# A change to a kernel

A Trainium2 kernel in raw Bass. Each change is traced through the code before it is run; then its result is given, and at the end why.

## The inputs

From the reference program:

~~~python
D_MODEL = 1024
BATCH = 1
SEQ = 256
DEPTH = 2
CHUNK = 64
N_BRANCH = 3
POOL_GROUPS = 4
POOL_GW = 128
POOL_W = POOL_GROUPS * POOL_GW
POOL_WINDOWS = (2, 4, 8, 16)
ML_HEADS = 4
ML_DH = 128
ML_W = ML_HEADS * ML_DH
CONV_W = 4
FOX_HEADS = 8
FOX_DH = 64
FOX_W = FOX_HEADS * FOX_DH
Q_BLOCK = 128
D_FF = 2816
N_EXPERTS = 8
TOP_K = 2
D_FF_EXPERT = 3584
MOE_BLOCK = 128
NORM_EPS = 1e-6
IN_SIZES = (POOL_W, ML_W, ML_W, ML_W, ML_W, ML_HEADS, ML_HEADS, FOX_W, FOX_W, FOX_W, FOX_HEADS, N_BRANCH * D_MODEL)
IN_W = sum(IN_SIZES)
N_DENSE = (DEPTH + 1) // 2
N_MOE = DEPTH // 2
DEPTH_2 = 1
HEAD_DIM = 64
RWKV_HEADS = 6
RWKV_W = RWKV_HEADS * HEAD_DIM
D_DECAY_LORA = 64
D_AAA_LORA = 64
D_GATE_LORA = 128
RWKV_SPLITS = (RWKV_W, RWKV_W, RWKV_W, D_DECAY_LORA, D_AAA_LORA, D_GATE_LORA)
RWKV_COLS = sum(RWKV_SPLITS)
GN_EPS = 64e-5
NSA_Q_HEADS = 6
NSA_KV_GROUPS = 2
NSA_Q_PER_KV = NSA_Q_HEADS // NSA_KV_GROUPS
NSA_W = NSA_Q_HEADS * HEAD_DIM
NSA_N_BRANCH = 3
CMP_LEN = 32
def setup_inputs(seed=0):
    out = dict(first_inputs(seed))
    for name, value in second_inputs(seed + 1).items():
        if name != "x":
            out[name + "_2"] = value
    return out
def setup_inputs(seed=0):
    import zlib
    import numpy as np
    out = dict(_drawn_inputs(seed))
    spreads = {}
    factors = {'ml_b_i': 64.0,
     'post_mix_norm_2': 3.577,
     'pre_ffn_norm_2': 3.566,
     'post_ffn_norm_2': 18.462,
     'rw_k_k_2': 27.071,
     'rw_k_a_2': 4.239,
     'rw_gn_w_2': 4.492,
     'rw_gn_b_2': 5.612,
     'cmp_pe_k_2': 64.0,
     'cmp_pe_v_2': 8.0,
     's5_lam_re_2': 64.0,
     's5_lam_im_2': 26.096,
     's5_log_dt_2': 27.136,
     's5_b_re_2': 37.088,
     's5_b_im_2': 36.808,
     's5_c_re_2': 35.6,
     's5_c_im_2': 36.2,
     'conv_b_2': 3.63,
     'ple_norm_2': 35.787}
    for name, (base, spread) in spreads.items():
        noise = np.random.default_rng([zlib.crc32(name.encode()), seed]).standard_normal(out[name].shape)
        drawn = base * np.exp(spread * noise) if base else spread * noise
        out[name] = __import__('jax').numpy.asarray(drawn.astype(out[name].dtype))
    for name, factor in factors.items():
        out[name] = (out[name] * factor).astype(out[name].dtype)
    return out
~~~

## The kernel

This version passes the check below. Parts that the changes do not touch are left out, as marked.

~~~python
from contextlib import ExitStack
import numpy as np
import concourse.bass as bass
from concourse import mybir
F32 = mybir.dt.float32
I32 = mybir.dt.int32
ALU = mybir.AluOpType
ACT = mybir.ActivationFunctionType
AX = mybir.AxisListType
P = 128
T = 256
TT = T // P
D = 1024
# ... lines 14 to 21 left out
FOX_HEADS, FOX_DH = 8, 64
# ... lines 23 to 25 left out
N_EXPERTS, D_FFE = 8, 3584
RW_HEADS, HD, RW_W = 6, 64, 384
# ... lines 28 to 38 left out
        self.sem, self.n = sem, 0
    def on(self, ins, by=1):
        ins.then_inc(self.sem, by)
        self.n += by
        return ins
# ... lines 44 to 46 left out
    def step(self, ins, signal=None):
# ... lines 48 to 52 left out
class Machine:
# ... lines 54 to 57 left out
        sem = lambda name: ctx.enter_context(nc.semaphore(name))
# ... lines 59 to 75 left out
        self.bank = [ctx.enter_context(nc.psum_tensor(f"bank{i}", [P, 512], F32)) for i in range(8)]
# ... lines 77 to 111 left out
        _, kt, n = self.plan[i]
# ... lines 113 to 131 left out
    def mm(self, pe, out, lhsT, rhs, start, stop, signal=None, **kw):
        ins = pe.matmul(out, lhsT, rhs, start=start, stop=stop, **kw)
        if signal is not None:
            signal.on(ins)
        elif self.owed:
            ins.then_inc(self.slabs_used, self.owed)
            self.used += self.owed
            self.owed = 0
        return ins
    def settle(self, pe, signal):
        pe.wait_ge(signal.sem, signal.n)
        if self.owed:
            pe.sem_inc(self.slabs_used, self.owed)
            self.used += self.owed
            self.owed = 0
# ... lines 147 to 149 left out
FOX_FIRST = (("gate", "br"),) * 8
# ... lines 151 to 230 left out
    m.xT = m.sb("xT", [P, KD, T])
    m.hT = m.sb("hT", [P, KD, T])
    m.ident = m.sb("ident", [P, P])
# ... lines 234 to 242 left out
    m.quarter = m.sb("quarter", [P, T])
# ... lines 244 to 375 left out
def par(m, name, at=0, j=0, n=1):
    t, r = m.at[(name, at)]
    return m.param[:, t, r + j:r + j + n]
def rmsnorm(m, src, dst, name, l=0, tmp=None, add_to=None, tiles=KD, width=D, extra=None):
    nc = m.nc
    with ExitStack() as ctx:
# ... lines 382 to 384 left out
        with nc.Block() as block:
            @block.scalar
            def _(act):
                act.activation(sq[:], src, ACT.Square).then_inc(sq_ready.sem, 1)
                act.wait_ge(sum_ready.sem, 1)
                act.activation(rstd[:], m.bank[7][:, 0:T // 4], ACT.Sqrt, scale=1.0 / width, bias=m.eps[:, 0:1]).then_inc(root_ready.sem, 1)
            @block.tensor
            def _(pe):
                pe.wait_ge(sq_ready.sem, 1)
                for k in range(tiles):
                    for j in range(4):
                        m.mm(pe, m.bank[7][32 * j:32 * j + 32, 0:T // 4], m.ones[:, 0:32], sq[:, k, 64 * j:64 * j + 64], k == 0,
# ... lines 397 to 400 left out
            def _(v):
# ... lines 402 to 404 left out
                k_.step(v.tensor_tensor(wide[:].rearrange("p (j n) -> p j n", j=4), m.quarter[:].rearrange("p (j n) -> p j n", j=4),
                                        rstd[:].rearrange("p (j n) -> p j n", j=1).broadcast_to([P, 4, T // 4]), ALU.mult), wide_ready)
                v.wait_ge(spread.sem, 1)
                for k in range(tiles):
                    to = dst[:, k, :] if add_to is None else sq[:, k, :]
                    ins = v.scalar_tensor_tensor(out=to, in0=src[:, k, :], scalar=par(m, name, l, k), in1=m.bank[6][:, 0:T],
# ... lines 411 to 415 left out
                extra(m, block)
            @block.sync
# ... lines 418 to 423 stand in the diff
    for k in range(tiles):
        for j in range(4):
            m.mm(pe, m.bank[7][32 * j:32 * j + 32, 0:T // 4], m.ones[:, 0:32], sq[:, k, 64 * j:64 * j + 64], k == 0,
                 k == tiles - 1, signal if k == tiles - 1 and j == 3 else None)
def widen(m, v, wide, rstd):
    four = lambda x: x.rearrange("p (j n) -> p j n", j=4)
    return v.tensor_tensor(four(wide), four(m.quarter[:]), rstd.rearrange("p (j n) -> p j n", j=1)
                           .broadcast_to([P, 4, T // 4]), ALU.mult)
def projections(m, jobs, evacuate, vector_extra=None, extra=None):
# ... lines 433 to 438 left out
    with nc.Block() as block:
        @block.tensor
        def _(pe):
            for i, (j, q, key, rhs, kt, outs, last) in enumerate(pairs):
# ... lines 443 to 445 left out
                for h, (c, n) in enumerate(outs):
                    for k in range(kt):
                        end = h == len(outs) - 1 and k == kt - 1
                        m.mm(pe, m.bank[i % 4][0:n, h * T:(h + 1) * T], w[:, k, c:c + n], rhs[:, k, :],
# ... lines 450 to 452 left out
            m.settle(pe, pair_ready)
# ... lines 454 to 466 left out
def first_projections(m, l, jobs, put, small_loads):
    nc = m.nc
    pairs = [(key, q, last) for key in jobs for q, last in ((0, False), (2, True))]
    with ExitStack() as ctx:
        xg = m.kept[:]
        rstd, wide = m.sb("norm_rstd", [P, T // 4], ctx=ctx), m.sb("norm_wide", [P, T], ctx=ctx)
        r = m.sb("norm_r", [P, T], ctx=ctx)
        sq_ready, xg_ready, sum_ready, root_ready, wide_ready, spread, r_ready, pair_ready, pair_out, vchain = m.signals(10)
# ... lines 475 to 480 stand in the diff
                        pe.wait_ge(pair_out.sem, i - 3)
                    for h in range(2):
                        for k in range(KD):
                            if l == 0 and i == 0 and h == 0:
                                pe.wait_ge(xg_ready.sem, k + 1)
                            m.mm(pe, m.bank[i % 4][:, h * T:(h + 1) * T], w[:, k, (q + h) * P:(q + h + 1) * P], xg[:, k, :],
# ... lines 487 to 496 left out
                m.settle(pe, pair_ready)
            @block.scalar
            def _(act):
                for h in range(0 if l else 2):
                    act.activation(m.hT[:, 4 * h:4 * h + 4, :], m.xT[:, 4 * h:4 * h + 4, :], ACT.Square).then_inc(sq_ready.sem, 1)
                act.wait_ge(sum_ready.sem, 1)
                act.activation(rstd[:], m.bank[7][:, 0:T // 4], ACT.Sqrt, scale=1.0 / D, bias=m.eps[:, 0:1]).then_inc(root_ready.sem, 1)
# ... lines 504 to 506 left out
            def _(v):
                k_ = Engine(v, vchain.sem)
                for k in range(0 if l else KD):
                    v.tensor_scalar(xg[:, k, :], m.xT[:, k, :], par(m, "mix_norm_g", l, k), None, ALU.mult).then_inc(xg_ready.sem, 1)
# ... lines 511 to 531 left out
def token_major(m, jobs):
    nc = m.nc
    ready, out = m.signals(2)
    with nc.Block() as block:
        @block.tensor
        def _(pe):
            i = 0
            for key, dst, c0, n in jobs:
                w = m.slab(pe, key)
                for t in range(TT):
                    if i >= 4:
                        pe.wait_ge(out.sem, i - 3)
                    for k in range(KD):
                        m.mm(pe, m.bank[i % 4][:, 0:n], m.hT[:, k, t * P:(t + 1) * P], w[:, k, c0:c0 + n], k == 0,
# ... lines 546 to 563 left out
class Filler:
# ... lines 565 to 571 left out
    def make(self, pe):
        m, i = self.m, self.made - self.made0
        kind, n = self.units[self.made]
        bank = m.bank[6 + i % 2]
        if i >= 2:
            pe.wait_ge(self.out.sem, i - 1)
        if kind == "fxv":
            w = m.slab(pe, (self.l, "fxv"))
            for k in range(KD):
                m.mm(pe, bank[:], m.hT[:, k, n * P:(n + 1) * P], w[:, k, :], k == 0, k == KD - 1,
                     self.ready if k == KD - 1 else None)
            last = n == 1
        elif kind == "br":
            b, h, c = n // 8, n // 4 % 2, n % 4
            w = m.slab(pe, (self.l, "br", b, h))
            for k in range(4):
                m.mm(pe, bank[:, 0:T], w[:, k, c * P:(c + 1) * P], self.ys[b][:, k, :], k == 0, k == 3,
                     self.ready if k == 3 else None)
            last = c == 3
        else:
            c = n % 4
            w = m.slab(pe, (self.l, "fxk") if kind == "fxk" else (self.l, "gate", n // 4 % 3, n // 12))
            for k in range(KD):
                m.mm(pe, bank[:, 0:T], w[:, k, c * P:(c + 1) * P], m.hT[:, k, :], k == 0, k == KD - 1,
                     self.ready if k == KD - 1 else None)
            last = c == 3
        if last:
            m.done_with_slab()
        self.made += 1
# ... lines 601 to 603 left out
        bank = self.m.bank[6 + i % 2]
# ... lines 605 to 629 left out
        fill = Filler(m, l, fk, fv, logits, (y_pool, y_ml), br)
# ... lines 631 to 665 left out
def local_mixers(m, l, u, cs, dT, wgrp, wsm, y_pool, raw, qk, mv, mo, fq, gi, gf, ff):
    nc = m.nc
    with ExitStack() as ctx:
# ... lines 669 to 675 left out
        with nc.Block() as block:
# ... lines 677 to 709 left out
            def _(act):
# ... lines 711 to 717 left out
                act.activation(ex[0:4, 0, :], ab[0:4, 0, :], ACT.Exp, scale=-1.0).then_inc(exp_ready.sem, 1)
                act.activation(ex[0:8, 1, :], ab[0:8, 1, :], ACT.Exp, scale=-1.0).then_inc(exp_ready.sem, 1)
# ... lines 720 to 728 left out
                for i in range(2):
                    act.wait_ge(pair_ready.sem, i + 3)
                    act.activation(fq[:, 2 * i:2 * i + 2, :], m.bank[(7, 0)[i]][:].rearrange("p (c n) -> p c n", c=2), ACT.Copy,
                                   scale=FOX_DH ** -0.5)
# ... lines 733 to 790 left out
def mlstm(m, l, ctx, qk, mv, mo, gi, gf, y_ml, fill):
# ... lines 792 to 805 left out
    with nc.Block() as block:
# ... lines 807 to 851 left out
        def _(act):
            def weights(i):
                b = i % 2
                act.wait_ge(e_ready.sem, i + 1)
                act.activation(floor[:, b, :], m.bank[0 + b][:, T:2 * T], ACT.Exp, scale=-1.0).then_inc(floor_ready.sem, 1)
# ... lines 857 to 863 left out
            for i in range(ML_HEADS):
# ... lines 865 to 869 left out
                act.activation(sq[:, b, :], h[:, b, :], ACT.Square).then_inc(sq_ready.sem, 1)
# ... lines 871 to 881 left out
        def _(pe):
# ... lines 883 to 888 left out
            def scores(i):
                b = i % 2
                if i >= 2:
                    pe.wait_ge(head_out.sem, i - 1)
                pe.matmul(m.bank[0 + b][:, 0:T], m.onehot[0:4, i, :], M[:], start=True, stop=True)
                pe.matmul(m.bank[0 + b][:, T:2 * T], m.onehot[0:4, i, :], FM[:], start=True, stop=True).then_inc(bc_ready.sem, 1)
                pe.matmul(m.bank[2 + b][:, 0:T], qk[:, 4 + i, 0:P], qk[:, i, :], start=True, stop=True)
                pe.matmul(m.bank[2 + b][:, T:384], qk[:, 4 + i, P:T], qk[:, i, P:T], start=True, stop=True).then_inc(qk_ready.sem, 1)
            scores(0)
            scores(1)
            fill.make(pe)
            for i in range(ML_HEADS):
# ... lines 901 to 907 left out
                fill.make(pe)
                fill.make(pe)
                pe.wait_ge(sq_ready.sem, i + 1)
                pe.matmul(m.bank[b][:, 0:T], m.ones[:], sq[:, b, :], start=True, stop=True).then_inc(ms_ready.sem, 1)
                fill.make(pe)
                if i + 1 < ML_HEADS:
                    fill.make(pe)
                if i + 2 < ML_HEADS:
                    scores(i + 2)
# ... lines 917 to 920 left out
def attention(m, name, ctx, heads, put, fill=None, early=None):
    nc = m.nc
    n = len(heads)
    S = m.sb(f"S_{name}", [P, 2, 384], ctx=ctx)
# ... lines 925 to 928 left out
    sc_ready, vchain, s_ready, max_ready, x_ready, p_ready, pt_ready, pt_out, o_ready, o_out = m.signals(10)
    if fill:
        fill.start()
    if early:
        early.start()
    share = [len(FOX_FIRST[i] + FOX_SECOND[i]) for i in range(FOX_HEADS)]
    with nc.Block() as block:
        @block.tensor
        def _(pe):
            def scores(i):
                q, k = heads[i]["q"], heads[i]["k"]
                b, hp, kp = i % 2, heads[i]["half"] * 64, heads[i]["kw"] * 64
                assert hp == kp
                if i >= 2:
                    pe.wait_ge(s_ready.sem, i - 1)
                row = heads[i].get("row")
                for t, (c, s) in enumerate(((0, P), (P, T))):
                    ins = pe.matmul(m.bank[b][:, c:c + s], q[0][hp:hp + 64, q[1], t * P:(t + 1) * P],
                                    k[0][kp:kp + 64, k[1], 0:s], start=True, stop=row is None)
                    if row is not None:
                        ins = pe.matmul(m.bank[b][:, c:c + s], row[0], row[1][:, 0:s], start=False, stop=True)
                ins.then_inc(sc_ready.sem, 1)
            for _ in FOX_LEAD if fill else ():
                fill.make(pe)
# ... lines 953 to 962 stand in the diff
                pe.transpose(m.bank[2 + b][:, 0:P], X[:, b, 0:P], m.ident[:])
                pe.transpose(m.bank[2 + b][:, P:T], X[:, b, P:T], m.ident[:])
                pe.transpose(m.bank[2 + b][:, T:384], X[:, b, T:384], m.ident[:]).then_inc(pt_ready.sem, 1)
                for _ in FOX_SECOND[i] if fill else ():
                    fill.make(pe)
# ... lines 968 to 970 left out
                if i >= 4 and i % 2 == 0:
                    pe.wait_ge(o_out.sem, i // 2 - 1)
# ... lines 973 to 978 stand in the diff
            def soften(i):
                b = i % 2
                v.wait_ge(sc_ready.sem, i + 1)
# ... lines 982 to 988 left out
            for i in range(n):
# ... lines 990 to 1000 left out
                if early and i == n - 1:
                    early.gated(v, k, slice(2, 4))
# ... lines 1003 to 1005 left out
        if early:
            @block.gpsimd
            def _(g):
                early.weigh(g)
        @block.scalar
        def _(act):
# ... lines 1012 to 1024 left out
            for j in range(share[n - 1] if fill else 0):
                fill.move(act)
                if early and j < 3:
                    early.gate(act, j)
# ... lines 1029 to 1067 left out
def merge(m, l, ctx, y_fox, gates, br, router):
# ... lines 1069 to 1071 left out
    added, sq_done, xg_done, sums_ready, part_out, tok_ready, root_ready, turned = m.signals(8)
    part_sums = m.sb(f"part_sums_{l}", [P, T], ctx=ctx) if router else None
    with m.nc.Block() as block:
        @block.tensor
        def _(pe):
# ... lines 1077 to 1114 left out
            else:
                sums(3)
                pe.wait_ge(added.sem, 2)
# ... lines 1118 to 1127 left out
        def _(act):
# ... lines 1129 to 1133 left out
            for q in range(4):
                act.wait_ge(added.sem, q + 1)
                act.activation(squares[:, 2 * q:2 * q + 2, :], m.xT[:, 2 * q:2 * q + 2, :], ACT.Square).then_inc(sq_done.sem, 1)
            if router:
                act.wait_ge(tok_ready.sem, 1)
                act.activation(router.r, m.bank[1][:, 0:32].rearrange("p (t n) -> p t n", t=TT)[:, :, N_EXPERTS], ACT.Sqrt,
                               scale=1.0 / D, bias=m.eps[:, 0:1]).then_inc(root_ready.sem, 1)
# ... lines 1141 to 1145 left out
        def _(v):
# ... lines 1147 to 1163 left out
            for q in range(4):
                v.wait_ge(pair_ready.sem, q + 1)
                ins = v.tensor_tensor(m.xT[:, 2 * q:2 * q + 2, :], m.xT[:, 2 * q:2 * q + 2, :],
                                      m.bank[4 + q][:].rearrange("p (c n) -> p c n", c=2), ALU.add)
                k.step(ins, added)
                for c in (2 * q, 2 * q + 1):
                    to = m.hT if router else m.kept
                    v.tensor_scalar(to[:, c, :], m.xT[:, c, :], par(m, "ffn_norm_g", l, c), None, ALU.mult)\
                        .then_inc(xg_done.sem, 1)
            if router:
# ... lines 1174 to 1177 left out
                for t in range(TT):
                    ins = v.scalar_tensor_tensor(out=router.lg[:, t, :], in0=m.bank[1][:, 16 * t:16 * t + N_EXPERTS],
# ... lines 1180 to 1182 left out
        def _(sp):
            if router:
                sp.dma_start(router.w[:, :, 0:N_EXPERTS], m.a["moe_w_router"][0].rearrange("(k p) e -> p k e", p=P))\
# ... lines 1186 to 1189 left out
def embed(m, pe, i, bank, signal=None):
    w = m.slab(pe, ("2", "ple"))
    for h in range(2):
        for k in range(PLE // P):
            m.mm(pe, m.bank[bank][:, h * T:(h + 1) * T], w[:, k, (2 * i + h) * P:(2 * i + h + 1) * P], m.ple_T[:, k, :],
                 k == 0, k == PLE // P - 1, signal if h == 1 and k == PLE // P - 1 else None)
def gated_ffn(m, name, norm, l, keys, act_tile, act_tile_v, tail, extra_bufs, post=None, extra=None):
# ... lines 1197 to 1200 left out
    with ExitStack() as ctx:
# ... lines 1202 to 1210 left out
        with nc.Block() as block:
            @block.tensor
            def _(pe):
                slab = lambda which, f: m.slab(pe, (keys[which], f // 4 * 512))
                def down(f):
                    pe.wait_ge(act_ready.sem, f + 1)
                    w = slab(2, f)
                    for c in range(KD):
                        signal = down_done if c == KD - 1 else tail_ready if f == nf - 1 and c % 2 else None
                        m.mm(pe, m.bank[4 + c // 2][:, (c % 2) * T:(c % 2 + 1) * T], w[:, f % 4, c * P:(c + 1) * P],
                             act[:, f % 4, :], f == 0 and c % 2 == 0, f == nf - 1, signal, skip_group_check=True)
# ... lines 1222 to 1229 stand in the diff
                    if f == RAW_BLOCKS:
                        pe.wait_ge(h_ready.sem, KD)
                    for h in range(2):
                        w = slab(h, f)
                        for k in range(KD):
                            if post and f == 0 and h == 0:
                                pe.wait_ge(xg_ready.sem, k + 1)
                            m.mm(pe, m.bank[f % 4][:, h * T:(h + 1) * T], w[:, k, (f % 4) * P:(f % 4 + 1) * P],
# ... lines 1238 to 1248 left out
                    if post and f == nf - 1:
                        pe.wait_ge(act_ready.sem, nf - 2)
                        pe.wait_ge(m.load_in[4], 16)
                        for k in range(PLE // P):
                            for t in range(TT):
                                ins = pe.transpose(m.bank[3][:, k * T + t * P:k * T + (t + 1) * P],
                                                   m.ple_in[:, t, k * P:(k + 1) * P], m.ident[:])
# ... lines 1256 to 1259 left out
                if post:
                    pe.wait_ge(p_in.sem, 1)
                    embed(m, pe, 0, 2)
                    for q in range(4):
                        pe.wait_ge(last_sq.sem, q + 1)
                        for c in (2 * q, 2 * q + 1):
                            for j in range(4):
                                m.mm(pe, m.bank[0][32 * j:32 * j + 32, 0:T // 4], m.ones[:, 0:32], xg[:, c, 64 * j:64 * j + 64],
# ... lines 1268 to 1274 left out
                m.settle(pe, down_done)
            @block.scalar
            def _(act_e):
                k = Engine(act_e, achain.sem)
                root = lambda n: act_e.activation(rstd[:], m.bank[7][:, 0:T // 4], ACT.Sqrt, scale=1.0 / D,
# ... lines 1280 to 1282 left out
                for c in range(KD if post else 0):
                    act_e.wait_ge(x_ready.sem, c // 2 + 1)
                    act_e.activation(xg[:, c, :], m.xT[:, c, :], ACT.Copy, scale=par(m, norm, l, c)).then_inc(xg_ready.sem, 1)
                    act_e.activation(m.hT[:, c, :], m.xT[:, c, :], ACT.Square).then_inc(sq_ready.sem, 1)
# ... lines 1287 to 1292 left out
                for q in range(0 if post else 4):
                    act_e.wait_ge(h_out.sem, q + 1)
                    act_e.activation(m.hT[:, 2 * q:2 * q + 2, :], m.xT[:, 2 * q:2 * q + 2, :], ACT.Square)
# ... lines 1296 to 1450 left out
        self.selT = sb("selT", [P, GRP, T])
# ... lines 1452 to 1455 left out
        self.ye = sb("ye", [P, GRP, T])
# ... lines 1457 to 1461 left out
class Prepared:
# ... lines 1463 to 1536 left out
    def vector(self, v, part):
# ... lines 1538 to 1541 left out
        if part == 0:
            v.tensor_copy(LR, par(m, "s5_lam_re_2", 0, 0, NT))
            k.step(v.tensor_copy(LI, par(m, "s5_lam_im_2", 0, 0, NT)))
# ... lines 1545 to 1591 left out
class Routes:
    def __init__(self, m, x, ctx):
# ... lines 1594 to 1598 left out
        self.diag = x.selT[:, 0:TT, 0:P]
    def start(self):
        self.vchain, self.gchain, self.consts, self.mask_ready, self.pos_ready, self.e_ready, self.top_ready, self.h_out, \
            self.first_sel, self.diag_ready, self.rb_ready, self.rb_out = self.m.signals(12)
# ... lines 1603 to 1609 stand in the diff
    w_in, some_ready, pair_ready, sig_ready, hid_ready, down_done, step_added, steps_ready = m.signals(8)
    index_ready, token_ready, pchain = m.signals(3)
    picked, brought = (Signal(x) for x in m.fetch)
# ... lines 1613 to 1621 left out
    with nc.Block() as block:
        @block.tensor
        def _(pe):
            def locate(e):
                pe.wait_ge(token_ready.sem, 1)
                pe.wait_ge(sel_ready.sem, e)
                for t in range(TT):
                    m.mm(pe, m.bank[4][:, 0:CAP], x.token[:, t, :], x.sel[:, t, :], t == 0, t == TT - 1,
                         gath if t == TT - 1 else None)
            def gather(e):
                for g in range(GRP):
                    for t in range(TT):
                        for cg in range(4):
                            end = g == GRP - 1 and t == TT - 1 and cg == 3
                            m.mm(pe, m.bank[4 + g // 2][32 * cg:32 * cg + 32, (g % 2) * T:(g % 2 + 1) * T],
                                 x.sel[:, t, 32 * g:32 * g + 32], x.h_tok[:, t, cg * T:(cg + 1) * T], t == 0 and g % 2 == 0,
                                 t == TT - 1, gath if end else None, skip_group_check=True)
            def expand(key, e, w, banks, ready, q0=0, q1=KD // 2):
                nb = waves(e)[w][1]
                for q in range(q0, q1):
                    s = m.slab(pe, (key, e, w, q))
                    for kk in range(2):
                        k = 2 * q + kk
                        for g in range(GRP):
                            for cg in range(4):
                                end = k == KD - 1 and g == GRP - 1 and cg == 3
                                m.mm(pe, banks[g][32 * cg:32 * cg + 32, 0:32 * nb], x.he[:, e % 2, g, k, :],
                                     chunk(s[:, kk, :], cg, nb), k == 0, k == KD - 1, ready if end else None,
                                     skip_group_check=True)
                    m.done_with_slab()
            def contract(e, w):
                nb = waves(e)[w][1]
                for b in range(nb):
                    s = m.slab(pe, ("ed", e, w, b // 4))
                    for g in range(GRP):
                        for cg in range(4):
                            first, last = w == 0 and b == 0, w == 1 and b == nb - 1
                            end = last and g == GRP - 1 and cg == 3
                            m.mm(pe, DN[g // 2][32 * cg:32 * cg + 32, (g % 2) * T:(g % 2 + 1) * T], x.actT[w][:, g, b, :],
                                 s[:, b % 4, cg * T:(cg + 1) * T], first and g % 2 == 0, last, d_done if end else None,
# ... lines 1662 to 1664 left out
            def bring():
                pe.wait_ge(weighed.sem, 2)
                for t in range(TT):
                    for c in range(KD):
                        ins = pe.transpose(SC[c // 2][:, c % 2 * T + t * P:c % 2 * T + (t + 1) * P],
# ... lines 1670 to 1676 stand in the diff
                    for g in range(GRP):
# ... lines 1678 to 1684 stand in the diff
                    e = (n % 2) * 4 + j
                    m.mm(pe, DN[j // 2][:, (j % 2) * T:(j % 2 + 1) * T], m.onehot[0:8, e, :], x.rowT[:, n // 2, :], True, True,
                         sp_ready if j == 3 else None)
# ... lines 1688 to 1700 left out
            for i, src in enumerate((x.pos, x.g)):
                for t in range(TT):
                    c = i * T + t * P
                    m.mm(pe, m.bank[6][0:8, c:c + P], src[:, t, :], m.ident[:], True, True,
                         rows_ready if i == 1 and t == 1 else None)
            for t in range(TT):
                m.mm(pe, m.bank[7][:, t * P:(t + 1) * P], m.ones[:], rt.diag[:, t, :], True, True, rt.rb_ready if t else None)
            for e in range(N_EXPERTS):
# ... lines 1709 to 1737 left out
                if e + 1 < N_EXPERTS:
                    locate(e + 1)
                if e == LAST:
# ... lines 1741 to 1748 stand in the diff
                    for k in range(KD):
                        ins = pe.matmul(m.bank[b][:, 0:T], w[:, k, :], m.hT[:, k, :], start=k == 0, stop=k == KD - 1)
                ins.then_inc(pair_ready.sem, 1)
                pe.wait_ge(hid_ready.sem, i + 1)
                for q in range(KD):
# ... lines 1754 to 1759 stand in the diff
                act.wait_ge(sp_ready.sem, n + 1)
                for j in range(2):
# ... lines 1762 to 1764 left out
            for q in range(4):
                part = x.h_tok[:, q // 2, :].rearrange("p (c b r) -> p b c r", c=4, r=32)[:, q % 2 * 4:q % 2 * 4 + 4]
                act.activation(part, m.bank[2 + q][:].rearrange("p (b c r) -> p b c r", c=4, r=32), ACT.Copy,
                               scale=router.r[:, q // 2:q // 2 + 1]).then_inc(rt.h_out.sem, 1)
# ... lines 1769 to 1776 left out
            for e in range(N_EXPERTS):
                if e:
                    act.wait_ge(d_done.sem, e)
                    if e >= 2:
                        act.wait_ge(written.sem, 64 * (e - 1))
                    act.activation(x.ye[:, 0:2, :], DN[0][:].rearrange("p (g n) -> p g n", g=2), ACT.Copy).then_inc(ye_ready.sem, 1)
                    act.wait_ge(ye_ready.sem, 2 * e)
                    for cg in range(4):
                        act.dma_start(x.y_rows[(e - 1) * CAP:e * CAP, cg * T:(cg + 1) * T].rearrange("(g r) n -> r g n", r=32),
                                      x.ye[32 * cg:32 * cg + 32]).then_inc(written.sem, 16)
# ... lines 1787 to 1799 left out
            act.wait_ge(d_done.sem, N_EXPERTS)
            act.wait_ge(written.sem, 64 * LAST)
            act.activation(x.ye[:, 0:2, :], DN[0][:].rearrange("p (g n) -> p g n", g=2), ACT.Copy).then_inc(ye_ready.sem, 1)
# ... lines 1803 to 1806 left out
        def _(v):
# ... lines 1808 to 1824 left out
            def combine(e):
                v.wait_ge(d_done.sem, e + 1)
                if e:
                    v.wait_ge(written.sem, 64 * e)
                v.tensor_copy(x.ye[:, 2, :], DN[1][:, 0:T]).then_inc(ye_ready.sem, 1)
# ... lines 1830 to 1832 left out
                for g in range(GRP):
                    ins = v.scalar_tensor_tensor(out=x.selT[:, g, :], in0=x.spread[:, 0, e, :], scalar=x.slot[:, g:g + 1],
# ... lines 1835 to 1856 left out
                k.step(v.scalar_tensor_tensor(out=x.h_tok[:, t, :], in0=x.second, scalar=x.pair_g[:, t, 1:2], in1=x.h_tok[:, t, :],
                                              op0=ALU.mult, op1=ALU.add), weighed)
            def add(n):
# ... lines 1860 to 1866 stand in the diff
                nf = D_FFE // P
                v.memset(x.rank[:], 1.0)
                k.step(v.tensor_scalar(x.active[:], x.count[:], float(CAP), None, ALU.is_gt))
                k.step(v.tensor_tensor_scan(x.rank[:], x.rank[:], x.active[:], 0.0, ALU.mult, ALU.add))
                jn = x.ids[:, 0, 0:N_EXTRA].rearrange("p (j a) -> p j a", a=1).broadcast_to([1, N_EXTRA, N_EXPERTS])
# ... lines 1872 to 1878 left out
                k.step(v.tensor_scalar(x.stepf[:, 3 * N_STEPS:], x.rank[:, N_EXPERTS - 1:], float(nf), 1.0, ALU.mult, ALU.add))
                v.tensor_copy(x.steps[:], x.stepf[:]).then_inc(steps_ready.sem, 1)
                v.tensor_scalar(x.spread[:, 0, N_EXPERTS, :], x.spread[:, 0, N_EXPERTS - 1, :], -1.0, float(2 * CAP - 1),
                                ALU.mult, ALU.add)
                v.tensor_copy(x.spread[:, 1, N_EXPERTS, :], x.spread[:, 1, N_EXPERTS - 1, :])
# ... lines 1884 to 1907 left out
            for t in range(TT):
                v.scalar_tensor_tensor(out=x.g[:, t, :], in0=rt.ex[:, t, :], scalar=d12[:, t, :], in1=mask[:, t, :],
                                       op0=ALU.mult, op1=ALU.mult)
                ins = v.tensor_scalar(rt.diag[:, t, :], m.ident[:], router.r[:, t:t + 1], None, ALU.mult)
            r_.step(ins, rt.diag_ready)
            k.step(v.tensor_reduce(x.diag[:], m.ident[:].rearrange("p (c n) -> p n c", c=4), AX.X, ALU.add))
# ... lines 1914 to 1919 left out
            for e in range(N_EXPERTS):
# ... lines 1921 to 1925 left out
                for w, (b0, nb) in enumerate(waves(e)):
# ... lines 1927 to 1939 left out
                    if w == 0 and e + 1 < N_EXPERTS:
# ... lines 1941 to 1944 left out
                if e + 1 < N_EXPERTS:
# ... lines 1946 to 1948 left out
                if e + 1 < N_EXPERTS:
                    gathered(e + 1)
# ... lines 1951 to 1957 stand in the diff
                v.scalar_tensor_tensor(out=x.some, in0=one(0), scalar=float(CAP), in1=one(1), op0=ALU.is_ge,
                                       op1=ALU.mult).then_inc(some_ready.sem, 1)
# ... lines 1960 to 1965 left out
                v.wait_ge(down_done.sem, i + 1)
                for q in range(4):
# ... lines 1968 to 1973 stand in the diff
            k.step(g.memset(rt.tri[:], 1.0))
            k.step(g.affine_select(out=rt.tri[:], in_=rt.tri[:], compare_op=ALU.is_gt, fill=0.0, base=0,
# ... lines 1976 to 1982 left out
            for i in range(2):
                k.step(g.iota(x.ids[:, i, :], pattern=[[1, N_EXPERTS]], base=1 - i, channel_multiplier=0,
                              allow_small_or_imprecise_dtypes=True))
            k.step(g.memset(x.stepf[:], 0.0))
            k.step(g.memset(x.stepf[:, 0:1], float(N_EXPERTS)))
            k.step(g.memset(x.stepf[:, N_STEPS:N_STEPS + 1], float(N_EXPERTS - 1)))
# ... lines 1989 to 2002 left out
            for e in range(1, N_EXPERTS):
# ... lines 2004 to 2009 left out
            g.wait_ge(he_ready.sem, N_EXPERTS)
# ... lines 2011 to 2018 left out
        def _(sp):
# ... lines 2020 to 2027 left out
            sp.wait_ge(at_ready.sem, half * N_EXPERTS)
            sp.wait_ge(weighed.sem, 2)
            sp.wait_ge(prep.masks_done.sem, 1)
            sp.sem_inc(step_added.sem, 1)
            with sp.Fori(0, count(sp)) as i:
                e = sp.value_load(x.steps[0:1, bass.ds(i + N_STEPS, 1)], min_val=0, max_val=N_EXPERTS - 1)
                f = sp.value_load(x.steps[0:1, bass.ds(i + 2 * N_STEPS, 1)], min_val=0, max_val=D_FFE // P - 1)
                sp.wait_ge(step_added.sem, i + 1)
# ... lines 2036 to 2056 left out
class Second:
# ... lines 2058 to 2094 left out
    def project(self):
# ... lines 2096 to 2099 left out
        xg1, xg, sq1, sq2 = slot(5, 0, KD, T), self.gates[:, 0:KD, :], mixT, rw[:, 0:KD, :]
# ... lines 2101 to 2111 left out
        with ExitStack() as ctx:
# ... lines 2113 to 2123 left out
            xg_ready, xg1_ready, squared, sum_ready, root_ready, rsum_ready, spread, h_done, bc_turned, bc_out = m.signals(10)
            moved = lambda eng, key, n: eng.wait_ge(rota.out.sem, at[key] + n)
            with m.nc.Block() as block:
                @block.tensor
                def _(pe):
# ... lines 2129 to 2158 left out
                    pe.wait_ge(squared.sem, 2)
                    sums(sq1, 7)
                    pe.wait_ge(squared.sem, 4)
# ... lines 2162 to 2186 left out
                    pe.transpose(m.bank[5][:, 0:64], hidT, m.ident[0:64, 0:64]).then_inc(hid_turned.sem, 1)
# ... lines 2188 to 2231 left out
                    for b3 in range(3):
                        b = rota.bank(pe)
                        for j in range(4):
                            h, t = 2 * b3 + j // 2, j % 2
                            ins = pe.transpose(b[0:N_CMP, j * P:(j + 1) * P], S[:, 2 * h + t, 0:N_CMP], m.ident[:])
# ... lines 2237 to 2243 left out
                    m.settle(pe, rota.ready)
                @block.scalar
                def _(act):
                    def copy(dst, n=P, w=T, scale=1.0):
                        b = rota.take(act)
                        rota.out.on(act.activation(dst, b[0:n, 0:w], ACT.Copy, scale=scale))
                    def raw_in(n):
                        if n >= 4:
                            act.wait_ge(shifted.sem, n - 3)
                        copy(raw[:, n % 4, 1:])
# ... lines 2254 to 2261 stand in the diff
                    root_ready.on(act.activation(r2, rsum, ACT.Sqrt, scale=1.0 / D, bias=m.eps[:, 0:1]))
                    act.wait_ge(spread.sem, 1)
                    for h in range(2):
# ... lines 2265 to 2269 left out
                    bc_out.on(act.activation(self.CT[2], m.bank[4][:, T:2 * T].rearrange("p (a n) -> p a n", a=2), ACT.Copy,
                                             scale=-1.0))
# ... lines 2272 to 2280 left out
                    act.activation(t1, kk, ACT.Square).then_inc(sq_ready.sem, 1)
# ... lines 2282 to 2294 left out
                    for j in range(3):
                        copy(q[:, j, :], scale=HD ** -0.5)
# ... lines 2297 to 2304 left out
                    for p in range(3):
                        b = rota.take(act)
                        rota.out.on(act.activation(sw[:, p, :], b[:, 0:T], ACT.Sigmoid, bias=par(m, "rw_w0_2", 0, p)))
                        b = rota.take(act)
                        rota.out.on(act.activation(av[:, p, :], b[:, 0:T], ACT.Sigmoid, bias=par(m, "rw_a0_2", 0, p)))
# ... lines 2310 to 2316 left out
                    act.activation(t1, t1, ACT.Exp, scale=-1.0).then_inc(exps.sem, 1)
# ... lines 2318 to 2331 left out
                def _(v):
                    s = Engine(v, vchain.sem)
                    def shift(j, key, n):
# ... lines 2335 to 2337 left out
                        s.step(v.scalar_tensor_tensor(out=rw[:, j, :], in0=rw[:, j, :], scalar=par(m, "shift_mu_2", 0, j),
                                                      in1=raw[:, b, 1:T + 1], op0=ALU.mult, op1=ALU.add), shifted)
                    for i in range(KD):
                        xg_ready.on(v.tensor_scalar(xg[:, i, :], m.xT[:, i, :], par(m, "final_norm_g", 0, i),
                                                    par(m, "pre_mix_norm_2", 0, i), ALU.mult, ALU.mult))
                    for i in range(KD):
                        xg1_ready.on(v.tensor_scalar(xg1[:, i, :], m.xT[:, i, :], par(m, "final_norm_g", 0, i), None, ALU.mult))
# ... lines 2345 to 2357 left out
                    for i in range(KD):
                        h_done.on(v.tensor_tensor(m.hT[:, i, :], xg[:, i, :], rs[:, 0, :], ALU.mult))
                        if i in (3, 5, 7):
                            j = i // 2 - 1
# ... lines 2362 to 2367 stand in the diff
                    for j in range(3):
                        shift(3 + j, "k", j)
                    for p in range(3):
                        ins = v.tensor_scalar(kk[:, p, :], k[:, p, :], par(m, "rw_k_k_2", 0, p), None, ALU.mult)
# ... lines 2372 to 2380 left out
                    for p in range(3):
                        ins = v.tensor_scalar(t2[:, p, :], av[:, p, :], -1.0, par(m, "rw_k_a_2", 0, p), ALU.add, ALU.mult)
                    s.step(ins)
                    s.step(v.scalar_tensor_tensor(out=k, in0=t2, scalar=1.0, in1=k, op0=ALU.add, op1=ALU.mult))
                    for p in range(3):
                        ins = v.tensor_scalar(bonus[:, p, :], k[:, p, :], par(m, "rw_r_k_2", 0, p), None, ALU.mult)
# ... lines 2387 to 2467 left out
    def attend(self):
# ... lines 2469 to 2485 left out
        with ExitStack() as ctx:
# ... lines 2487 to 2490 left out
            mat_ready, mat_out, turned, turned_out, lm_ready, x_in, p_ready, pp_out, dx_ready, dxt_ready, x_out, xt_out, \
                sc_ready, s_ready, max_ready, e_ready, sm_ready, pt_ready, pt_out, o_ready, o_out, vchain, gchain, late_ready, late_out, late_in, angled, summed = m.signals(28)
# ... lines 2493 to 2498 left out
            with m.nc.Block() as block:
                @block.tensor
                def _(pe):
# ... lines 2502 to 2511 left out
                    def scores(i):
                        h, br = i % NSA_HEADS, i // NSA_HEADS
                        hp = R2[h % 2]
                        key = 2 + br + (0 if h // 3 == h % 2 else 4)
                        if i >= 2:
                            pe.wait_ge(s_ready.sem, i - 1)
                        for t, (c, s) in enumerate(((0, P), (P, T))):
                            ins = pe.matmul(m.bank[i % 2][:, c:c + s], q[hp, h // 2, t * P:(t + 1) * P], kv[hp, key, 0:s],
                                            start=True, stop=True)
                        sc_ready.on(ins)
# ... lines 2522 to 2628 left out
                def _(v):
# ... lines 2630 to 2634 left out
                    def soften(i):
                        b = i % 2
                        v.wait_ge(sc_ready.sem, i + 1)
# ... lines 2638 to 2700 left out
                def _(act):
# ... lines 2702 to 2719 left out
                    for i, (src, dst, t) in enumerate(turns):
                        act.wait_ge(turned.sem, i + 1)
                        turned_out.on(act.activation(dst[:, t, :], m.bank[4 + i % 4][:, 0:RW_W], ACT.Copy,
                                                     scale=-1.0 if src is self.beta else 1.0))
# ... lines 2724 to 2787 left out
    def scan(self):
# ... lines 2789 to 2794 left out
        R = flat_(self.PP).rearrange("p (t n) -> p t n", t=TT)
# ... lines 2796 to 2803 left out
        with ExitStack() as ctx:
# ... lines 2805 to 2817 left out
            with m.nc.Block() as block:
# ... lines 2819 to 3056 left out
                def _(act):
# ... lines 3058 to 3078 left out
                    act.activation(sq, O, ACT.Square).then_inc(sq_ready.sem, 1)
                    act.wait_ge(var_ready.sem, 1)
                    for p in range(3):
                        ins = act.activation(sq[:, p, :], m.bank[2 + p // 2][:, (p % 2) * T:(p % 2 + 1) * T], ACT.Sqrt,
                                             scale=1.0 / HD, bias=m.eps[:, 1:2])
# ... lines 3084 to 3126 left out
def last_norms(m):
    nc, a = m.nc, m.a
    ORDER = (0, 2, 1, 3, 4, 6, 5, 7)
    with ExitStack() as ctx:
# ... lines 3131 to 3135 left out
        with nc.Block() as block:
# ... lines 3137 to 3177 left out
            def _(act):
# ... lines 3179 to 3184 left out
                act.activation(g[:], e[:], ACT.Square).then_inc(sq_ready.sem, 1)
                act.wait_ge(sum_ready.sem, 1)
                act.activation(r2[:], m.bank[7][:, T // 4:T // 2], ACT.Sqrt, scale=1.0 / D, bias=m.eps[:, 0:1]).then_inc(root_ready.sem, 1)
# ... lines 3188 to 3193 left out
            def _(v):
# ... lines 3195 to 3200 left out
                for k in range(KD):
                    k_.step(v.scalar_tensor_tensor(out=sq[:, k, :], in0=m.hT[:, k, :], scalar=par(m, "post_ffn_norm_2", 0, k),
                                                   in1=m.bank[6][:, 0:T], op0=ALU.mult, op1=ALU.mult))
                    v.tensor_tensor(m.xT[:, k, :], m.xT[:, k, :], sq[:, k, :], ALU.add).then_inc(x_ready.sem, 1)
# ... lines 3205 to 3210 left out
                for i, n in enumerate(ORDER):
                    v.wait_ge(sig_ready.sem, i + 1)
                    k_.step(v.tensor_tensor(e[:, n, :], e[:, n, :], g[:, n, :], ALU.mult))
                    v.tensor_tensor(e[:, n, :], e[:, n, :], m.xT[:, n, :], ALU.add).then_inc(out_ready.sem, 1)
# ... lines 3215 to 3268 left out
~~~

## The check

Each version is built for the chip and then run in the instruction-level simulator with its race detector on. The run must end, and the outputs must be finite and agree with the reference within bounds. A version can fail by a data race, a semaphore race, a deadlock, NaN or inf, wrong values, a read of memory that it has not written, or a refusal by the build. The simulator fills memory that was never written with NaN and refuses most reads of bytes that still belong to an earlier tile.

## Change 1, to the kernel above

~~~diff
--- before.py
+++ after.py
@@ -418,6 +418,9 @@
             def _(sp):
                 m.prefetch(sp)
         m.end_block()
+def stay_awake(m, pe, bank, n):
+    for _ in range(n):
+        pe.matmul(m.bank[bank][:, 0:T], m.ident[:], m.quarter[:], start=True, stop=True)
 def compact(x, n):
     return x.rearrange("p (c n) -> p c n", c=1).broadcast_to([P, n, x.shape[1]])
 def quarter_sums(m, pe, sq, tiles, signal):
@@ -475,6 +478,7 @@
         with nc.Block() as block:
             @block.tensor
             def _(pe):
+                stay_awake(m, pe, 5, 3 if l else 4)
                 for i, (key, q, last) in enumerate(pairs):
                     w = m.slab(pe, (l, key))
                     if i >= 4:
@@ -953,10 +957,11 @@
             scores(0)
             for i in range(n):
                 b, hp = i % 2, heads[i]["half"] * 64
-                if i + 1 < n:
-                    scores(i + 1)
-                for _ in FOX_FIRST[i] if fill else ():
-                    fill.make(pe)
+                for j in range(len(FOX_FIRST[i]) + 1 if fill else 1):
+                    if j == (1 if fill and i == 0 else 0) and i + 1 < n:
+                        scores(i + 1)
+                    if j < (len(FOX_FIRST[i]) if fill else 0):
+                        fill.make(pe)
                 pe.wait_ge(p_ready.sem, i + 1)
                 if i >= 2:
                     pe.wait_ge(pt_out.sem, i - 1)
@@ -973,6 +978,8 @@
                 pe.matmul(o[op:op + 64, 0:T], heads[i]["v"][:, 0, :], PT[:, b, 0:T], start=True, stop=True)
                 pe.matmul(o[op:op + 64, P:T], heads[i]["v"][:, 1, :], PT[:, b, T:384], start=False, stop=True,
                           skip_group_check=True).then_inc(o_ready.sem, 1)
+            if early:
+                stay_awake(m, pe, 0, 4)
         @block.vector
         def _(v):
             k = Engine(v, vchain.sem)
@@ -1222,8 +1229,10 @@
                     if f % 4 == 3 or f == nf - 1:
                         m.done_with_slab()
                 if post:
+                    stay_awake(m, pe, 5, 2)
                     pe.wait_ge(wide_ready.sem, 1)
                     spread.on(pe.matmul(m.bank[6][:, 0:T], m.ones[:], wide[:], start=True, stop=True))
+                    stay_awake(m, pe, 5, 4)
                 for f in range(nf):
                     if f >= 4:
                         pe.wait_ge(act_ready.sem, f - 3)
@@ -1603,7 +1612,7 @@
 def experts(m, x, prep, router, rt):
     nc = m.nc
     G, U, DN = m.bank[0:3], m.bank[3:6], m.bank[6:8]
-    SC = [m.bank[i] for i in range(4)]
+    SC, LAST_SC = [m.bank[i] for i in range(4)], [m.bank[i] for i in range(4, 8)]
     chunk = lambda ap, cg, nb: ap.rearrange("p (b c r) -> p c b r", c=4, r=32)[:, cg]
     gath, he_ready, g_ready, sg_ready, u_ready, mul_done, at_ready, d_done, ye_ready, sc_ready, added, sel_ready, selT_ready, \
         rows_ready, rows_out, sp_ready, sp_out, vchain = m.signals(18)
@@ -1670,7 +1679,6 @@
                                            x.h_tok[:, t, c * P:(c + 1) * P], m.ident[:])
                 sc_ready.on(ins)
             def scatter(e):
-                pe.wait_ge(added.sem, 1)
                 pe.wait_ge(ye_ready.sem, 2 * (e + 1))
                 pe.wait_ge(selT_ready.sem, 1)
                 for hf in range(2):
@@ -1678,7 +1686,7 @@
                         for cg in range(4):
                             r = slice(32 * cg, 32 * cg + 32)
                             end = hf == 1 and g == GRP - 1 and cg == 3
-                            m.mm(pe, SC[cg][:, hf * T:(hf + 1) * T], x.ye[r, g, hf * P:(hf + 1) * P], x.selT[r, g, :],
+                            m.mm(pe, LAST_SC[cg][:, hf * T:(hf + 1) * T], x.ye[r, g, hf * P:(hf + 1) * P], x.selT[r, g, :],
                                  g == 0, g == GRP - 1, sc_ready if end else None, skip_group_check=True)
             def spread(n):
                 for j in range(4):
@@ -1741,8 +1749,8 @@
                     bring()
                 pe.wait_ge(at_ready.sem, half * e + half)
                 contract(e, 1)
-            scatter(N_EXPERTS - 1)
-            m.settle(pe, sc_ready)
+            m.settle(pe, d_done)
+            pe.wait_ge(added.sem, 1)
             with pe.Fori(0, count(pe)) as i:
                 pe.wait_ge(w_in.sem, i * 48 + 48)
                 for b, w in ((4, wg), (5, wu)):
@@ -1754,6 +1762,8 @@
                     ins = pe.matmul(m.bank[q // 2][:, (q % 2) * T:(q % 2 + 1) * T], x.wd[:, q * P:(q + 1) * P], x.hidden,
                                     start=True, stop=True)
                 ins.then_inc(down_done.sem, 1)
+            scatter(N_EXPERTS - 1)
+            m.settle(pe, sc_ready)
         @block.scalar
         def _(act):
             def spread_out(n):
@@ -1860,7 +1870,7 @@
                 v.wait_ge(sc_ready.sem, n)
                 for cg in range(4):
                     ins = v.tensor_tensor(m.xT[:, 2 * cg:2 * cg + 2, :], m.xT[:, 2 * cg:2 * cg + 2, :],
-                                          SC[cg][:].rearrange("p (c n) -> p c n", c=2), ALU.add)
+                                          (SC, LAST_SC)[n - 1][cg][:].rearrange("p (c n) -> p c n", c=2), ALU.add)
                 ins.then_inc(added.sem, 1)
             def plan_steps():
                 wide = lambda ap: ap.rearrange("p (a c) -> p a c", a=1).broadcast_to([1, N_EXTRA, N_EXPERTS])
@@ -1951,7 +1961,6 @@
                 if e in (3, 5):
                     prep.vector(v, e // 2 - 1)
             combine(N_EXPERTS - 1)
-            add(2)
             with v.Fori(0, count(v)) as i:
                 c = v.value_load(x.steps[0:1, bass.ds(i, 1)], min_val=0, max_val=N_EXPERTS)
                 one = lambda part: x.spread[:, part, bass.ds(c, 1), :].rearrange("p a n -> p (a n)")
@@ -1968,6 +1977,7 @@
                     ins = v.tensor_tensor(m.xT[:, 2 * q:2 * q + 2, :], m.xT[:, 2 * q:2 * q + 2, :],
                                           m.bank[q][:].rearrange("p (c n) -> p c n", c=2), ALU.add)
                 ins.then_inc(step_added.sem, 1)
+            add(2)
         @block.gpsimd
         def _(g):
             k = Engine(g, rt.gchain.sem)
@@ -2254,8 +2264,9 @@
                     for h in range(2):
                         squared.on(act.activation(sq1[:, 4 * h:4 * h + 4, :], m.xT[:, 4 * h:4 * h + 4, :], ACT.Square))
                     for h in range(2):
-                        act.wait_ge(xg1_ready.sem, 4 * h + 4)
-                        squared.on(act.activation(sq2[:, 4 * h:4 * h + 4, :], xg1[:, 4 * h:4 * h + 4, :], ACT.Square))
+                        for i in range(4 * h, 4 * h + 4):
+                            ins = act.activation(sq2[:, i, :], m.xT[:, i, :], ACT.Square, scale=par(m, "final_norm_g", 0, i))
+                        squared.on(ins)
                     act.wait_ge(sum_ready.sem, 1)
                     root_ready.on(act.activation(r1, m.bank[7][:, 0:T // 4], ACT.Sqrt, scale=1.0 / D, bias=m.eps[:, 0:1]))
                     act.wait_ge(rsum_ready.sem, 1)
@@ -2362,6 +2373,7 @@
                             v.wait_ge(rota.ready.sem, j + 1)
                             rota.out.on(v.tensor_tensor(kv[:, j, :], m.bank[j][:, 0:T], rs[:, 0, :], ALU.mult))
                     v.wait_ge(xg1_ready.sem, KD)
+                    v.wait_ge(squared.sem, 4)
                     v.wait_ge(root_ready.sem, 4)
                     for i in range(KD):
                         v.tensor_tensor(m.xT[:, i, :], xg1[:, i, :], rs[:, 1, :], ALU.mult)
~~~

### Trace

1. Hunks in order.
   - `stay_awake` is a new helper: n fp32 matmuls `m.ident` x `m.quarter` into columns 0:T of one bank.
   - `first_projections`: 3 or 4 of them into bank 5.
   - `attention`: `scores(i+1)` goes after the first filler unit when i is 0. With `early`, 4 dummies go to bank 0 after the head loop.
   - `gated_ffn`, `post`: 2 dummies in bank 5 before the spread and 4 after it.
   - `experts`: `LAST_SC` is banks 4..7. `scatter` drops the `added` wait and writes `LAST_SC`. `settle(d_done)` and the `added` wait come before PE's `Fori`, and `scatter(7)` after it.
   - Vector: `add(2)` reads `LAST_SC` and moves behind its `Fori`.
   - `project`: `sq2` comes from `m.xT` with a scale. Vector gains `wait_ge(squared.sem, 4)`.

2. `stay_awake` operands: both are SBUF fp32 tensors of [P, P] and [P, T]. The output is 256 fp32 columns, half a bank, so the matmul is legal. `m.ident` and `m.quarter` are allocated in the setup. The lines that fill them are left out, so who writes them before layer 0's first block cannot be read here.

3. `first_projections`, bank 5: PE writes pairs to `m.bank[i % 4]`, the root reads bank 7, and the printed lines put no reader on bank 5. Each dummy starts and stops its own group, so it leaves no accumulation open in bank 5. Closed on the printed lines.

4. `attention`, loop rewrite. With filler and i=0, `FOX_FIRST[0]` has 2 units, so j runs 0, 1, 2. j=0 makes a unit; j=1 does `scores(1)` then a unit; j=2 does nothing. For i=3: j=0 does `scores(4)` then a unit, j=1 a unit. At i=7, `i + 1 < n` is false and only units are made. Without filler, `range(1)` gives `scores(i+1)` alone. Counts are unchanged. Can the early unit block `scores(1)`? Unit u waits for `out >= u-1`, that is, for earlier units to be moved by Scalar. Those Scalar lines are left out; nothing printed makes the move of a lead unit depend on head 1.

5. `attention`, bank 0 dummies: bank 0 last held head 6's scores. Vector reads them in `soften(6)`. PE has passed `p_ready >= 8` by then, which follows head 7's softening, later on Vector than head 6's. The read is over, and the write is safe.

6. `gated_ffn`: bank 5 is later used by `down`, for c=2 and 3. There, f=0 and c=2 has start true, which clears the bank's bits by the Trainium skill's page on PSUM; c=3 then overwrites. The dummies leave nothing in the sum, and PE is the only writer. Closed.

7. `experts`, PE side. `settle(d_done)` waits for the full 8 and pays any owed slab credit, which `scatter`'s `mm` calls used to pay. The loop writes banks 4 and 5, whose U data was consumed before `at_ready >= half*8`. It also writes banks 0..3, read by `add(1)`, and `added >= 1` is awaited before the loop. The removed wait is therefore replaced for those banks.

8. `scatter(7)` after the loop writes banks 4..7. Banks 4 and 5 feed the hidden product, and PE waits `hid_ready >= i+1` each trip. Banks 6 and 7 are `DN`, read by the two copies that raise `ye_ready` to 16, which scatter awaits. Each row group cg has its own bank, and for each half g=0 starts and g=2 stops, so the accumulation is right. `sc_ready` reaches 2 (bring 1, scatter 1), matching `add(2)`.

9. Does the delayed scatter meet a rewritten operand? `x.ye` and `x.selT` must survive the loop. Vector's loop writes `x.some` and then the hidden product. The definitions of `x.some` and `x.hidden` are left out, so aliasing is undecided.

10. Vector side, trip count. `x.steps` takes its count from `rank * nf + 1`, so the loop runs at least once whatever the routing. Its last trip does four `v.tensor_tensor(m.xT[...], m.xT[...], bank q, ALU.add)`; only the last carries `then_inc(step_added.sem, 1)`. `add(2)` follows at once, and its only wait is `v.wait_ge(sc_ready.sem, n)` with n=2. It then reads and writes the same four `m.xT` slices.

11. Does `sc_ready >= 2` cover the loop's last adds? After its last `down_done` increment PE leaves the loop and runs `scatter`, waiting on `ye_ready >= 16` and `selT_ready >= 1`, both independent of the last trip's adds. PE does not wait on `step_added`; the printed wait on it is in `sp`, one per trip, and it precedes a load. So the final scatter can finish while Vector's adds of that trip are still running: no semaphore path leads from them to `add(2)`.

12. Does Vector's own order close it? The Trainium skill's VectorE page says the DRAIN does not make a same-engine read-after-write safe and that a semaphore, or one intervening DVE op, removes the stale read seen there. Slice 0 has three adds in between, so stale values on silicon are doubtful; the check, however, runs a race detector. The passing code orders such pairs by semaphore even at a distance: `v.wait_ge(xg1_ready.sem, KD)` is Vector waiting on its own increments before reading `xg1`, and `k.step(ins, added)` stands before the `tensor_scalar` that reads `m.xT` in `merge`.

13. Was the old order covered? `add(2)` stood before the loop. The first loop add waited on `down_done >= 1`, which PE raises after `hid_ready`, raised after work Vector issued later than `add(2)`. Trip i to trip i+1 goes through `step_added`, `sp`, `w_in` and PE. Both had a semaphore path; only the new order lacks one.

14. `project`: `sq2` is now the square of gain times `m.xT`, equal to the square of `xg1`. Scalar still increments `squared` to 4 after its last chunk. The new reads of `m.xT` meet Vector's in-place rewrite, and `v.wait_ge(squared.sem, 4)` orders that. Closed.

15. Weighing: the arithmetic, banks and semaphore counts close. The left-out aliasing and setup lines stay open without evidence against them. The open fault is the read-modify-write of `m.xT` in `add(2)` straight after the last trip's adds, with no semaphore between them, on every run since the loop has at least one trip. The forecast is a data race on `m.xT`; the remaining doubt is whether the detector accepts in-order Vector neighbours.

Verdict before the run: it fails with a data race (chance of passing: 32 in 100).

### Result

The version failed with a data race.

~~~text
RaceCondition: Single-core race (core 0)
READ(xT) without proper synchronization with prior op WRITE(xT) which is DVE instruction #802, but this READ is only synchronized with DVE instructions through #801.
Prior Instruction I-12092 : DVE TensorTensor wait:S[phase0_23]>=R[DVE_tmp_12077] out=[dt.float32@xT_set:[[2048, 128], [1, 512]]] in=[dt.float32@xT_set:[[2048, 128], [1, 512]], dt.float32@bank0_set:[[512, 128], [1, 512]]] op=AluOpType.add 
Current Instruction I-12099 : DVE TensorTensor wait:S[phase0_9]>=2 out=[dt.float32@xT_set:[[2048, 128], [1, 512]]] in=[dt.float32@xT_set:[[2048, 128], [1, 512]], dt.float32@bank4_set:[[512, 128], [1, 512]]] op=AluOpType.add 
~~~

## Trying a fix

Step 11 found this fault: DVE #802, I-12092, is an add of Vector's loop, and I-12099 is in `add(2)`, whose `sc_ready` wait of 2 covers DVE only through #801. Vector must wait on `step_added`; inside the loop, the needed count is known as i + 2.

~~~diff
--- before.py
+++ after.py
@@ -1978,4 +1978,5 @@
                                           m.bank[q][:].rearrange("p (c n) -> p c n", c=2), ALU.add)
                 ins.then_inc(step_added.sem, 1)
+                v.wait_ge(step_added.sem, i + 2)
             add(2)
         @block.gpsimd
~~~

SP's opening increment plus Vector's i + 1 increments make i + 2, so each trip's adds are complete before Vector goes on, and `add(2)` follows the last of them. The next increment is issued after the wait, so no semaphore race appears, and nothing that SP needs is delayed into a cycle. What remains is the left-out aliasing of `x.ye` and `x.selT`, and the later bank 5 dummies, which the first race may have hidden. Chance of passing: 77 in 100.

The patched version passed the check.

The run confirms that the wait on `step_added` closes the reported race and that no second fault follows it in this check; the patched version was not run on a chip. The patch is a cure. Because the wait stands in the loop, it applies on each trip, although the pair needs it only after the last; it gives up any overlap of a trip's adds with Vector's next trip. No run tested the dummy-matmul hunks alone.

## Why change 1 failed

The rule comes from the message: the checker wants a completion path from a write to a later read of the same bytes, even between two DVE instructions of one queue. Before the change, `add(2)` stood ahead of the loop, whose adds wait on `down_done`.

On a chip, the adds for q = 1, 2, 3 lie between the pair. The VectorE page says one intervening DVE op removed the measured stale read, so likely only the checker objects. This exact pair on a chip: not run.

The trace in hindsight. The forecast was right, and steps 10 and 11 decided it. Step 15's remaining doubt, whether the detector accepts in-order Vector neighbours, is settled by the message: it does not, even at a distance of three adds. Steps 2 and 9 left the filling of `m.ident` and `m.quarter`, and the aliasing of `x.some` and `x.hidden`, to left-out lines. The patched version keeps both as they were, so neither fails this check. Step 13 rested on left-out lines for what raises `hid_ready` and `w_in`; the runs are consistent with it.

To carry over. When an in-place accumulation is moved behind a loop on the same Vector queue, check that an explicit drain of Vector stands between them, or that a wait ahead of it, its own or an earlier one on that queue, is met only after the loop's last writes to the same buffer are complete; a semaphore raised by another engine that awaited those writes neither directly nor through other engines does not order them for the race detector.
